# A change to a kernel

A Trainium2 kernel in raw Bass. Each change is traced through the code before it is run; then its result is given, and at the end why.

## The inputs

From the reference program:

~~~python
D_MODEL = 1024
BATCH = 1
SEQ = 512
DEPTH = 2
N_MIXERS = 2
N_A_LAYERS = (DEPTH + 1) // 2
N_B_LAYERS = DEPTH // 2
D_FF = 2816
CHUNK = 128
A_INNER = D_MODEL
A_GROUPS = 8
A_GROUP_DIM = A_INNER // A_GROUPS
B_HEADS = 16
B_HEAD_DIM = D_MODEL // B_HEADS
Q_BLOCK = 128
RMS_EPS = 1e-6
LN_EPS = 1e-5
kernel_name = "hybrid_gmlp_stickbreak_macaron"
_drawn_inputs = setup_inputs
def setup_inputs(seed: int = 0) -> dict:
    key = jax.random.key(seed)
    ks = jax.random.split(key, 16)
    f32 = jnp.float32
    def dense(k, shape, fan_in):
        return jax.random.normal(k, shape, f32) * (fan_in ** -0.5)
    x = jax.random.normal(ks[0], (BATCH, SEQ, D_MODEL), f32)
    norm_pre = 1.0 + 0.05 * jax.random.normal(ks[1], (DEPTH, 3, D_MODEL), f32)
    norm_post = 1.0 + 0.05 * jax.random.normal(ks[2], (DEPTH, 3, D_MODEL), f32)
    ffn_w_gate = dense(ks[3], (DEPTH, 2, D_MODEL, D_FF), D_MODEL)
    ffn_w_up = dense(ks[4], (DEPTH, 2, D_MODEL, D_FF), D_MODEL)
    ffn_w_down = dense(ks[5], (DEPTH, 2, D_FF, D_MODEL), D_FF)
    a_w_in = dense(ks[6], (N_A_LAYERS, D_MODEL, 2 * A_INNER), D_MODEL)
    a_ln_g = 1.0 + 0.05 * jax.random.normal(ks[7], (N_A_LAYERS, A_INNER), f32)
    a_w_s = dense(ks[8], (N_A_LAYERS, A_GROUPS, CHUNK, CHUNK), CHUNK)
    a_b_s = 1.0 + 0.1 * jax.random.normal(ks[9], (N_A_LAYERS, A_GROUPS, CHUNK), f32)
    a_w_out = dense(ks[10], (N_A_LAYERS, A_INNER, D_MODEL), A_INNER)
    b_w_qkv = dense(ks[11], (N_B_LAYERS, D_MODEL, 3 * D_MODEL), D_MODEL)
    b_w_o = dense(ks[12], (N_B_LAYERS, D_MODEL, D_MODEL), D_MODEL)
    return {"x": x, "norm_pre": norm_pre, "norm_post": norm_post,
            "ffn_w_gate": ffn_w_gate, "ffn_w_up": ffn_w_up, "ffn_w_down": ffn_w_down,
            "a_w_in": a_w_in, "a_ln_g": a_ln_g, "a_w_s": a_w_s, "a_b_s": a_b_s,
            "a_w_out": a_w_out, "b_w_qkv": b_w_qkv, "b_w_o": b_w_o}
def setup_inputs(seed=0):
    import zlib
    import numpy as np
    out = dict(_drawn_inputs(seed))
    spreads = {}
    factors = {}
    for name, (base, spread) in spreads.items():
        noise = np.random.default_rng([zlib.crc32(name.encode()), seed]).standard_normal(out[name].shape)
        drawn = base * np.exp(spread * noise) if base else spread * noise
        out[name] = __import__('jax').numpy.asarray(drawn.astype(out[name].dtype))
    for name, factor in factors.items():
        out[name] = (out[name] * factor).astype(out[name].dtype)
    return out
~~~

## The kernel

This version passes the check below. Parts that the changes do not touch are left out, as marked.

~~~python
from contextlib import ExitStack
import concourse.bass as bass
from concourse import mybir
from concourse.alu_op_type import AluOpType as ALU
ACT = mybir.ActivationFunctionType
F32 = mybir.dt.float32
F32R = mybir.dt.float32r
BF16 = mybir.dt.bfloat16
P = 128
DM = 1024
KC = DM // P
T = 512
TT = T // P
# ... lines 14 to 16 left out
G = 8
RMS_EPS = 1e-6
LN_EPS = 1e-5
HD = 64
# ... lines 21 to 37 stand in the diff
          b_w_qkv, b_w_o, out):
    ctx = ExitStack()
    with ctx:
        cursor = [(nc.sbuf_base + 31) // 32 * 32]
        def place(name, shape, dt=F32, at=None):
            n = (4 if dt != BF16 else 2)
            for d in shape[1:]:
                n *= d
            if at is None:
                at = cursor[0]
                cursor[0] += (n + 31) // 32 * 32
            return nc.alloc_sbuf_tensor_at(name, shape, dt, offset=at), at + n
        def sb(name, shape, dt=F32):
            return place(name, shape, dt)[0]
        h = sb("h", [P, KC, T])
        xn_hi = sb("xn_hi", [P, KC, T], F32R)
        xn_lo = sb("xn_lo", [P, KC, T], F32R)
# ... lines 55 to 62 stand in the diff
        ident = sb("ident", [P, P])
        ones = sb("ones", [P, P])
# ... lines 65 to 71 stand in the diff
        rstd = sb("rstd", [P, 2, TT])
        s_tok = sb("s_tok", [P, TT])
        e2 = sb("e2", [P, TT])
# ... lines 75 to 80 stand in the diff
        hid_lo, end_ffn = place("hid_lo", [P, NF, T], F32R, at=a1)
        u, a1 = place("u", [P, KC, T], at=after_m)
        v, a1 = place("v", [P, TT, DM], at=a1)
        y_hi, a1 = place("y_hi", [P, KC, T], F32R, at=a1)
        y_lo, a1 = place("y_lo", [P, KC, T], F32R, at=a1)
        wsT, a1 = place("wsT", [P, G, P], at=a1)
        bias_bc, a1 = place("bias_bc", [P, G, P], at=a1)
        vst, a1 = place("vst", [P, 40], at=a1)
        ws_raw, _ = place("ws_raw", [P, G, P], at=region)
# ... lines 90 to 114 stand in the diff
        g_loaded = sem("g_loaded")
        gm_loaded = sem("gm_loaded")
        const_ready = sem("const_ready")
        const2_ready = sem("const2_ready")
# ... lines 119 to 121 left out
        hi_ready = sem("hi_ready")
        lo_ready = sem("lo_ready")
        w_used = sem("w_used")
        acc_done = sem("acc_done")
        m_evac = sem("m_evac")
        msq_ready = sem("msq_ready")
        msum_done = sem("msum_done")
# ... lines 129 to 136 left out
        applied = sem("applied")
        h_ready = sem("h_ready")
        xhi_ready = sem("xhi_ready")
        xlo_ready = sem("xlo_ready")
# ... lines 141 to 144 left out
        silu_ready = sem("silu_ready")
        y_ready = sem("y_ready")
# ... lines 147 to 153 stand in the diff
        vn_ready = sem("vn_ready")
        ws_masked = sem("ws_masked")
# ... lines 156 to 159 left out
        sp_done = sem("sp_done")
        yt_ready = sem("yt_ready")
# ... lines 162 to 167 stand in the diff
        qk_lo_ready = sem("qk_lo_ready")
        z_ready = sem("z_ready")
        e_step = sem("e_step")
        pad_ready = sem("pad_ready")
        sp_ready = sem("sp_ready")
        sphi_ready = sem("sphi_ready")
        splo_ready = sem("splo_ready")
        loga_ready = sem("loga_ready")
        a_ready = sem("a_ready")
        ahi_ready = sem("ahi_ready")
        alo_ready = sem("alo_ready")
        o_ready = sem("o_ready")
        ohi_ready = sem("ohi_ready")
        olo_ready = sem("olo_ready")
# ... lines 182 to 185 left out
        def gain(pre, s, d):
            _, layer, j = SUBS[s]
            j = {"ffn": 2 * j, "gmlp": 1, "attn": 1}[SUBS[s][0]]
            at = (0 if pre else 6 * KC) + (layer if SUBS[s][0] != "attn" else 1) * 3 * KC + j * KC + d
# ... lines 190 to 195 stand in the diff
            for tt in range(TT):
                sp.dma_start(x_in[:, tt, :], x[0, tt * P:(tt + 1) * P, :]).then_inc(x_loaded, 16)
# ... lines 198 to 200 left out
            def load(n, par, src, view):
                if not (isinstance(n, int) and n < 2):
                    sp.wait_ge(lo_ready, n - 1)
                sp.dma_start(view(raw[:, par, :]), src).then_inc(raw_loaded[par], 16)
            def by_k(dst):
# ... lines 206 to 258 left out
            for tt in range(TT):
                sp.wait_ge(out_even, tt + 1)
                sp.wait_ge(out_odd, tt + 1)
                sp.dma_start(out[0, tt * P:(tt + 1) * P, :], o_tok[:, tt, :]).then_inc(stored, 16)
            sp.wait_ge(stored, 16 * TT)
        @block.gpsimd
        def _(pool):
            pool.memset(ident[:, :], 0.0).then_inc(const_ready, 1)
            pool.memset(ones[:, :], 1.0).then_inc(const_ready, 1)
            pool.memset(eps_col[:, 0:1], RMS_EPS).then_inc(const_ready, 1)
# ... lines 269 to 281 stand in the diff
                pool.tensor_tensor(sqa[:, :], m[:, 0, :], m[:, 2, :], ALU.add).then_inc(hsum_even, 1)
                for i, d in enumerate((4, 6)):
                    pool.wait_ge(hsq_ready, 8 * s + d + 1)
# ... lines 285 to 297 stand in the diff
                pre_sums(s)
                if kind == "gmlp":
                    pool.wait_ge(gm_loaded, 32)
# ... lines 301 to 314 stand in the diff
            def split(pair, par):
                for c in range(2):
                    split_unit(pair, par, c)
# ... lines 318 to 324 stand in the diff
            def pre_hi(s, d):
                act.wait_ge(h_ready, 8 * s + d + 1)
                act.activation(xn_hi[:, d, :], h[:, d, :], ACT.Copy, scale=gain(True, s, d)).then_inc(xhi_ready, 1)
            def pre_squares(s):
                for d in range(KC):
                    act.wait_ge(h_ready, 8 * s + d + 1)
                    act.activation(m[:, d, :], h[:, d, :], ACT.Square).then_inc(hsq_ready, 1)
            def pre_stat(s):
# ... lines 333 to 343 stand in the diff
                b = BASE[s]
                if s:
                    split_unit(b + 1, (b + 1) % 2, 0)
                for d in range(KC):
                    pre_hi(s, d)
                if s:
                    split_unit(b + 1, (b + 1) % 2, 1)
# ... lines 351 to 356 left out
            for s, (kind, _, _) in enumerate(SUBS):
# ... lines 358 to 381 left out
                if kind == "gmlp":
# ... lines 383 to 407 left out
                    act.activation(vst[:, 20:24], vst[:, 16:20], ACT.Sqrt, bias=eps_col[:, 1:2],
                                   scale=1.0 / DM).then_inc(ln_std, 1)
# ... lines 410 to 413 left out
                    def y_high(g):
                        act.wait_ge(ym_ready, g + 1)
                        act.activation(y_hi[:, g, :], yt[:, g % 2, :], ACT.Copy).then_inc(yhi_ready, 1)
# ... lines 417 to 426 left out
                    split(b + 10, b % 2)
# ... lines 428 to 491 stand in the diff
                post(s)
            for q in range(1, 2 * TT, 2):
                act.wait_ge(out_turned, q + 1)
                act.activation(o_tok[:, q // 2, T:2 * T], bank[q][:, :], ACT.Copy).then_inc(out_odd, 1)
        @block.vector
        def _(dve):
            def split_unit(pair, par, c):
                dve.wait_ge(hi_ready, 2 * pair + c + 1)
                dve.tensor_tensor(w_lo[:, 2 * par + c, :], raw[:, c, :], w_hi[:, 2 * par + c, :].bitcast(F32),
                                  ALU.subtract).then_inc(lo_ready, 1)
            def split(pair, par):
                split_unit(pair, par, 0)
                split_unit(pair, par, 1)
# ... lines 505 to 533 left out
            def post(s):
                for d in range(KC):
                    if d < KC - 1:
                        dve.wait_ge(acc_done, (KC - 1) * s + d + 1)
                    else:
                        dve.wait_ge(w_used, 2 * BASE[s + 1])
# ... lines 540 to 542 left out
                dve.scalar_tensor_tensor(out=s_tok[:, :], in0=bank[0][:, 0:TT], scalar=1.0 / DM, in1=e2[:, :],
                                         op0=ALU.mult, op1=ALU.add).then_inc(s_ready, 1)
                root(2 * s + 1)
# ... lines 546 to 551 stand in the diff
                    split_unit(b + 1, (b + 1) % 2, 0)
                    dve.wait_ge(bc_ready, 2 * s)
                    LAG = 3
# ... lines 555 to 560 stand in the diff
                else:
                    for d in range(KC):
                        pre_lo(s, d)
                pre_rest(s)
# ... lines 565 to 571 stand in the diff
            for d in range(KC):
                dve.wait_ge(turned, d + 2)
                dve.tensor_copy(h[:, d, :], bank[(d + 1) % KC][:, :]).then_inc(h_ready, 1)
# ... lines 575 to 577 left out
            for s, (kind, _, _) in enumerate(SUBS):
                b = BASE[s]
# ... lines 580 to 606 left out
                if kind == "gmlp":
# ... lines 608 to 655 left out
                    split(b + 10, b % 2)
# ... lines 657 to 729 stand in the diff
                post(s)
# ... lines 731 to 756 stand in the diff
                pe.matmul(dst[:, :], ones[:, :], diag[:, :, :].rearrange("p c t -> p (c t)"), start=True,
                          stop=True).then_inc(bc_ready, 1)
# ... lines 759 to 777 stand in the diff
                        last.then_inc(w_used, 2)
                    if hooks and k == 3:
# ... lines 780 to 789 stand in the diff
                split_ready(pair)
                par = pair % 2
                for c in range(2):
                    for kk in range(2):
                        k = 4 * half + 2 * c + kk
                        if arriving:
                            pe.wait_ge(xhi_ready, 8 * s + k + 1)
                            pe.wait_ge(xlo_ready, 8 * s + k + 1)
                        for tt in range(TT):
                            tk = slice(tt * P, (tt + 1) * P)
                            w = slice(kk * T, (kk + 1) * T)
                            last = passes(bank[4 + tt][:, :], xn_hi[:, k, tk], xn_lo[:, k, tk],
                                          w_hi[:, 2 * par + c, w], w_lo[:, 2 * par + c, w], k == 0, k == KC - 1)
                    last.then_inc(w_used, 1)
            def project_unit(par, c, x_hi, x_lo, start, bank_wait=None):
                for d in range(KC):
# ... lines 806 to 808 left out
                    last = passes(bank[d][:, :], w_hi[:, 2 * par + c, w], w_lo[:, 2 * par + c, w], x_hi, x_lo,
# ... lines 810 to 832 left out
            for s, (kind, _, _) in enumerate(SUBS):
# ... lines 834 to 861 left out
                if kind == "gmlp":
# ... lines 863 to 896 left out
                    for k in range(6):
                        if k % 2 == 0:
                            split_ready(b + 8 + k // 2)
# ... lines 900 to 902 left out
                    split_ready(b + 11)
                    pe.wait_ge(ylo_ready, KC)
                    project_last((b + 11) % 2, y_hi[:, 6:8, :], y_lo[:, 6:8, :])
                if kind == "attn":
# ... lines 907 to 972 stand in the diff
                            split_ready(b + 12 + k // 2)
                        project_unit((b + k // 2) % 2, k % 2, o_hi[:, k, :], o_lo[:, k, :], k == 0)
                    split_ready(b + 15)
                    project_last((b + 15) % 2, o_hi[:, 6:8, :], o_lo[:, 6:8, :])
                post_stats(s)
            pe.wait_ge(h_ready, 8 * NSUB + 8)
            for q in range(2 * TT):
                for c in range(4):
                    last = pe.transpose(bank[q][:, c * P:(c + 1) * P],
                                        h[:, 4 * (q % 2) + c, (q // 2) * P:(q // 2 + 1) * P], ident[:, :])
                last.then_inc(out_turned, 1)
# ... lines 984 to 1000 left out
~~~

## The check

Each version is built for the chip and then run in the instruction-level simulator with its race detector on. The run must end, and the outputs must be finite and agree with the reference within bounds. A version can fail by a data race, a semaphore race, a deadlock, NaN or inf, wrong values, a read of memory that it has not written, or a refusal by the build. The simulator fills memory that was never written with NaN and refuses most reads of bytes that still belong to an earlier tile. The race detector takes semaphore waits and drains, with what follows from them, as order. Queue order serves between TensorE's matmuls and transposes, except in the row-tile case below; on another engine it does not order a compute instruction's write after an earlier compute instruction's read, whatever the distance. It also counts as data races, when nothing orders them, two engines on one PSUM bank and 32-partition quadrant, reads included; two matmuls from different row tiles of one tiling mode into one bank and quadrant; and two Pool instructions in which different Q7 cores both read or both write the same 16 partitions, the cores being counted from each operand's start partition. A wait on an engine's compute instruction covers its earlier compute instructions. Most reads of SBUF or PSUM bytes last written under another tensor's name are refused, padding included.

## Change 1, to the kernel above

~~~diff
--- before.py
+++ after.py
@@ -21,17 +21,17 @@
 HEAD_PAIRS = 8
 QSCALE = HD ** -0.5
 MASKED = -1e30
-BW = [T - P * b for b in range(TT)]
-BOFF = [0, 512, 896, 1280]
-PAD0, PAD1 = 1152, 1280
+BQ = [0, 128, 256, 256]
+BOFF = [0, 512, 896, 1152]
+BPOS = [(0, 0), (1, 128), (2, 0), (2, 256)]
 AW = 1408
-MM_Q0 = [0, 128, 256, 256]
-MM_OFF = [0, 512, 896, 1152]
+PIECES = [(0, 512, 0, 512), (640, 1536, 512, 1408)]
 SUBS = [("ffn", 0, 0), ("gmlp", 0, 0), ("ffn", 0, 1), ("ffn", 1, 0), ("attn", 0, 0), ("ffn", 1, 1)]
 PAIRS = {"ffn": NF + NF // 2, "gmlp": 12, "attn": 16}
 BASE = [sum(PAIRS[k] for k, _, _ in SUBS[:s]) for s in range(len(SUBS) + 1)]
 NPAIR = BASE[-1]
 NSUB = len(SUBS)
+OWN_ADDS = 2
 def slots(pair):
     return 2 * (pair % 2), 2 * (pair % 2) + 1
 def build(nc, x, norm_pre, norm_post, w_gate, w_up, w_down, a_w_in, a_ln_g, a_w_s, a_b_s, a_w_out,
@@ -55,8 +55,9 @@
         raw = sb("raw", [P, 2, UNIT])
         w_hi = sb("w_hi", [P, 4, UNIT], F32R)
         w_lo = sb("w_lo", [P, 4, UNIT], F32R)
-        sq = sb("sq", [P, 2, T])
+        sqa_at = cursor[0]
         sqa = sb("sqa", [P, T])
+        sqb_at = cursor[0]
         sqb = sb("sqb", [P, T])
         diag = sb("diag", [P, TT, P])
         rbc = sb("rbc", [P, T])
@@ -65,7 +66,7 @@
         neg_tri = sb("neg_tri", [P, P], F32R)
         neg_ones = sb("neg_ones", [P, P], F32R)
         ident_bf = sb("ident_bf", [P, P], BF16)
-        mask_bf = sb("mask_bf", [P, P], BF16)
+        mask_bf = sb("mask_bf", [P, 2 * P], BF16)
         NG = 12 * KC + KC
         gcol = sb("gcol", [P, NG])
         std = sb("std", [P, 2, TT])
@@ -75,6 +76,7 @@
         eps_col = sb("eps_col", [P, 2])
         region = cursor[0]
         m, after_m = place("m", [P, KC, T], at=region)
+        sq, after_sq = place("sq", [P, KC, T], at=after_m)
         t1, a1 = place("t1", [P, 2, T], at=region)
         yf, _ = place("yf", [P, 2, T], at=a1)
         hid_hi, a1 = place("hid_hi", [P, NF, T], F32R, at=after_m)
@@ -90,25 +92,26 @@
         ut, a1 = place("ut", [P, 2, T], at=region + 4096)
         yt, a1 = place("yt", [P, 2, T], at=a1)
         vsq, _ = place("vsq", [P, DM], at=a1)
-        e_t, a1 = place("e_t", [P, AW], at=region)
-        p_hi, a1 = place("p_hi", [P, AW], F32R, at=a1)
-        p_lo, a1 = place("p_lo", [P, AW], F32R, at=a1)
-        assert a1 >= after_m
+        e_t, a1 = place("e_t", [P, 2, AW], at=region)
+        p_hi, a1 = place("p_hi", [P, 2, AW], F32R, at=a1)
+        p_lo, a1 = place("p_lo", [P, 2, AW], F32R, at=a1)
+        assert a1 >= after_sq
         o_hi, a1 = place("o_hi", [P, KC, T], F32R, at=a1)
         o_lo, a1 = place("o_lo", [P, KC, T], F32R, at=a1)
-        v_hi, a1 = place("v_hi", [P, TT, DM], F32R, at=a1)
-        v_lo, a1 = place("v_lo", [P, TT, DM], F32R, at=a1)
-        vp_hi, a1 = place("vp_hi", [P, TT, P], F32R, at=a1)
-        vp_lo, a1 = place("vp_lo", [P, TT, P], F32R, at=a1)
+        vt, a1 = place("vt", [P, TT, DM], at=a1)
         qk_hi, a1 = place("qk_hi", [P, 2, 2, T], F32R, at=a1)
-        qk_lo, end_attn = place("qk_lo", [P, 2, 2, T], F32R, at=a1)
-        qy = sq
+        qk_lo, a1 = place("qk_lo", [P, 2, 2, T], F32R, at=a1)
+        qy, end_attn = place("qy", [P, 2, T], at=a1)
+        vp_hi, _ = place("vp_hi", [P, TT, P], F32R, at=sqa_at)
+        vp_lo, _ = place("vp_lo", [P, TT, P], F32R, at=sqb_at)
         x_in, _ = place("x_in", [P, TT, DM], at=after_m)
         g_rows, _ = place("g_rows", [P, P], at=after_m + 16384)
         tri_f, _ = place("tri_f", [P, 4, P], at=after_m + 20480)
+        pre_root, _ = place("pre_root", [P, 1], at=after_m + 24576)
         o_tok, _ = place("o_tok", [P, TT, DM], at=after_m)
         assert max(end_ffn, end_attn) <= nc.sbuf_usable_end, (end_ffn, end_attn, nc.sbuf_usable_end)
-        bank = [ctx.enter_context(nc.psum_tensor(f"bank{i}", [P, T], F32)) for i in range(8)]
+        psum = ctx.enter_context(nc.psum_tensor("psum", [P, 8 * T], F32))
+        bank = [psum[:, i * T:(i + 1) * T] for i in range(8)]
         def sem(name):
             return ctx.enter_context(nc.semaphore(name))
         x_loaded = sem("x_loaded")
@@ -147,7 +150,6 @@
         hid_hi_ready = sem("hid_hi_ready")
         hid_lo_ready = sem("hid_lo_ready")
         v_ready = sem("v_ready")
-        vlo_ready = sem("vlo_ready")
         ln_step = sem("ln_step")
         ln_sq = sem("ln_sq")
         ln_std = sem("ln_std")
@@ -162,6 +164,7 @@
         ym_ready = sem("ym_ready")
         yhi_ready = sem("yhi_ready")
         ylo_ready = sem("ylo_ready")
+        vp_copied = sem("vp_copied")
         vp_ready = sem("vp_ready")
         qy_ready = sem("qy_ready")
         qk_hi_ready = sem("qk_hi_ready")
@@ -190,6 +193,7 @@
             return gcol[:, at:at + 1]
         def ffn_index(s):
             return sum(k == "ffn" for k, _, _ in SUBS[:s])
+        Z0 = [0, 3 * T]
         block = ctx.enter_context(nc.Block())
         @block.sync
         def _(sp):
@@ -269,13 +273,13 @@
             pool.memset(eps_col[:, 1:2], LN_EPS).then_inc(const_ready, 1)
             pool.memset(tri_f[:, 0, :], -1.0).then_inc(const_ready, 1)
             pool.memset(tri_f[:, 1, :], -1.0).then_inc(const_ready, 1)
-            pool.memset(tri_f[:, 2, :], MASKED).then_inc(const_ready, 1)
+            pool.memset(tri_f[:, 2:4, :], MASKED).then_inc(const_ready, 1)
             pool.wait_ge(const_ready, 7)
             pool.affine_select(out=ident[:, :], in_=ident[:, :], compare_op=ALU.not_equal, fill=1.0,
                                base=0, pattern=[[-1, P]], channel_multiplier=1).then_inc(const_ready, 1)
             pool.affine_select(out=tri_f[:, 0, :], in_=tri_f[:, 0, :], compare_op=ALU.is_ge, fill=0.0,
                                base=0, pattern=[[-1, P]], channel_multiplier=1).then_inc(const_ready, 1)
-            pool.affine_select(out=tri_f[:, 2, :], in_=tri_f[:, 2, :], compare_op=ALU.is_ge, fill=0.0,
+            pool.affine_select(out=tri_f[:, 3, :], in_=tri_f[:, 3, :], compare_op=ALU.is_ge, fill=0.0,
                                base=0, pattern=[[-1, P]], channel_multiplier=1).then_inc(const_ready, 1)
             def pre_sums(s):
                 pool.wait_ge(hsq_ready, 8 * s + 3)
@@ -285,13 +289,14 @@
                     pool.wait_ge(hsum_even, 3 * s + i + 1)
                     pool.tensor_tensor(sqa[:, :], sqa[:, :], m[:, d, :], ALU.add).then_inc(hsum_even, 1)
             def post(s):
-                pool.wait_ge(msq_ready, 8 * s + 2)
-                pool.tensor_tensor(sqa[:, :], sq[:, 0, :], sq[:, 1, :], ALU.add).then_inc(msum_done, 1)
-                for d in range(2, 7):
+                for i, d in enumerate(range(1, 5)):
                     pool.wait_ge(msq_ready, 8 * s + d + 1)
-                    pool.wait_ge(msum_done, 6 * s + d - 1)
-                    pool.tensor_tensor(sqa[:, :], sqa[:, :], sq[:, d % 2, :], ALU.add).then_inc(msum_done, 1)
-                for d in range(KC):
+                    if d == 1:
+                        pool.tensor_tensor(sqa[:, :], sq[:, 0, :], sq[:, 1, :], ALU.add).then_inc(msum_done, 1)
+                    else:
+                        pool.wait_ge(msum_done, 4 * s + i)
+                        pool.tensor_tensor(sqa[:, :], sqa[:, :], sq[:, d, :], ALU.add).then_inc(msum_done, 1)
+                for d in range(OWN_ADDS, KC):
                     pool.wait_ge(applied, 8 * s + d + 1)
                     pool.tensor_tensor(h[:, d, :], h[:, d, :], m[:, d, :], ALU.add).then_inc(h_ready, 1)
             for s, (kind, _, _) in enumerate(SUBS):
@@ -301,14 +306,31 @@
                     pool.affine_select(out=ws_raw[:, :, :], in_=ws_raw[:, :, :], compare_op=ALU.is_ge, fill=0.0,
                                        base=0, pattern=[[0, G], [-1, P]], channel_multiplier=1).then_inc(ws_masked, 1)
                 if kind == "attn":
-                    pool.wait_ge(vlo_ready, 2 * TT)
+                    b = BASE[s]
+                    def split_unit(pair, par, c):
+                        pool.wait_ge(hi_ready, 2 * pair + c + 1)
+                        pool.wait_ge(lo_ready, 2 * pair + c)
+                        pool.tensor_tensor(w_lo[:, 2 * par + c, :], raw[:, c, :], w_hi[:, 2 * par + c, :].bitcast(F32),
+                                           ALU.subtract).then_inc(lo_ready, 1)
                     def stage_v(p):
-                        pool.tensor_copy(vp_hi[:, :, :], v_hi[:, :, bass.ds(p * P, P)].bitcast(F32)).then_inc(vp_ready, 1)
-                        pool.tensor_copy(vp_lo[:, :, :], v_lo[:, :, bass.ds(p * P, P)].bitcast(F32)).then_inc(vp_ready, 1)
+                        pool.tensor_copy(diag[:, :, :], vt[:, :, bass.ds(p * P, P)]).then_inc(vp_copied, 1)
+                        pool.wait_ge(vp_copied, p + 1)
+                        pool.tensor_tensor(vp_hi[:, :, :], diag[:, :, :], diag[:, :, :], ALU.max).then_inc(vp_ready, 1)
+                        pool.wait_ge(vp_ready, 2 * p + 1)
+                        pool.tensor_tensor(vp_lo[:, :, :], diag[:, :, :], vp_hi[:, :, :].bitcast(F32),
+                                           ALU.subtract).then_inc(vp_ready, 1)
+                    def head_pair(p, par):
+                        for e in range(2):
+                            split_unit(p + (b + 8), (b + par) % 2, e)
+                        pool.wait_ge(o_ready, 2 * p + 2)
+                        stage_v(p + 1)
+                    pool.wait_ge(v_ready, 4 * TT)
                     stage_v(0)
-                    with pool.Fori(1, HEAD_PAIRS) as p:
-                        pool.wait_ge(o_ready, 2 * p)
-                        stage_v(p)
+                    with pool.Fori(0, 3) as i:
+                        head_pair(2 * i, 0)
+                        head_pair(2 * i + 1, 1)
+                    pool.wait_ge(o_ready, 14)
+                    stage_v(7)
                 post(s)
         @block.scalar
         def _(act):
@@ -318,7 +340,7 @@
             def split_unit(pair, par, c):
                 act.wait_ge(raw_loaded[c], 16 * pair + 16)
                 if not (isinstance(pair, int) and pair < 2):
-                    act.wait_ge(w_used, 2 * pair - 2)
+                    act.wait_ge(w_used, 2 * pair + (c - 3))
                 act.activation(w_hi[:, 2 * par + c, :], raw[:, c, :], ACT.Copy).then_inc(hi_ready, 1)
             def stat(t, scale, bias, src):
                 act.activation(std[:, t % 2, :], src, ACT.Sqrt, bias=bias, scale=scale).then_inc(std_ready, 1)
@@ -333,11 +355,10 @@
                 act.wait_ge(ss_ready, 2 * s + 1)
                 stat(2 * s, 1.0 / DM, eps_col[:, 0:1], bank[2][:, 0:TT])
             def post(s):
+                act.activation(pre_root[:, :], ones[:, 0:1], ACT.Sqrt)
                 for d in range(KC):
                     act.wait_ge(m_evac, 8 * s + d + 1)
-                    if d >= 2:
-                        act.wait_ge(msum_done, 6 * s + max(1, d - 2))
-                    act.activation(sq[:, d % 2, :], m[:, d, :], ACT.Square).then_inc(msq_ready, 1)
+                    act.activation(sq[:, d, :], m[:, d, :], ACT.Square).then_inc(msq_ready, 1)
                 act.wait_ge(s_ready, s + 1)
                 stat(2 * s + 1, 4.0 if SUBS[s][0] == "ffn" else 1.0, 0.0, s_tok[:, :])
             def boundary(s):
@@ -428,64 +449,68 @@
                     split(b + 11, (b + 11) % 2)
                     split(b + 12, b % 2)
                 if kind == "attn":
-                    def v_high(c):
+                    def v_out(c):
                         act.wait_ge(w_used, 2 * b + (4 if c == 0 else 10))
                         act.wait_ge(rstd_ready, 2 * s + 1)
                         for tt in range(TT):
-                            act.activation(v_hi[:, tt, c * T:(c + 1) * T], bank[4 + tt][:, :], ACT.Copy,
+                            act.activation(vt[:, tt, c * T:(c + 1) * T], bank[4 + tt][:, :], ACT.Copy,
                                            scale=rstd[:, 0, tt:tt + 1]).then_inc(v_ready, 1)
                     def qk_high(p, par, c):
                         act.wait_ge(qy_ready, 2 * p + c + 1)
                         act.activation(qk_hi[:, par, c, :], qy[:, c, :], ACT.Copy,
                                        scale=QSCALE if c == 0 else 1.0).then_inc(qk_hi_ready, 1)
-                    def head_keep(n):
+                    def keep_exp(n, e):
                         act.wait_ge(z_ready, n + 1)
-                        if not (isinstance(n, int) and n == 0):
-                            act.wait_ge(alo_ready, n)
-                        for i in range(TT):
-                            act.activation(e_t[:, BOFF[i]:BOFF[i] + BW[i]], bank[i][:, P * i:T], ACT.Abs).then_inc(e_step, 1)
-                        act.wait_ge(e_step, 8 * n + 4)
-                        act.activation(e_t[:, 0:PAD0], e_t[:, 0:PAD0], ACT.Exp, scale=-1.0).then_inc(e_step, 1)
-                        act.activation(e_t[:, PAD1:AW], e_t[:, PAD1:AW], ACT.Exp, scale=-1.0).then_inc(e_step, 1)
-                        act.wait_ge(e_step, 8 * n + 6)
-                        act.activation(e_t[:, 0:PAD0], e_t[:, 0:PAD0], ACT.Ln, bias=ones[:, 0:1]).then_inc(e_step, 1)
-                        act.activation(e_t[:, PAD1:AW], e_t[:, PAD1:AW], ACT.Ln, bias=ones[:, 0:1]).then_inc(e_step, 1)
-                    def head_weights(n):
+                        if not (isinstance(n, int) and n < 2):
+                            act.wait_ge(alo_ready, n - 1)
+                        for p0, p1, s0, s1 in PIECES:
+                            act.activation(e_t[:, e, s0:s1], psum[:, Z0[e] + p0:Z0[e] + p1], ACT.Abs).then_inc(e_step, 1)
+                        act.wait_ge(e_step, 4 * n + 2)
+                        act.activation(e_t[:, e, :], e_t[:, e, :], ACT.Exp, scale=-1.0).then_inc(e_step, 1)
+                    def keep_ln(n, e):
+                        act.wait_ge(e_step, 4 * n + 3)
+                        act.activation(e_t[:, e, :], e_t[:, e, :], ACT.Ln, bias=ones[:, 0:1]).then_inc(e_step, 1)
+                    def weights(n, e):
                         act.wait_ge(loga_ready, n + 1)
-                        for i in range(TT):
-                            act.activation(e_t[:, BOFF[i]:BOFF[i] + BW[i]], bank[i][:, P * i:T], ACT.Exp).then_inc(a_ready, 1)
+                        for p0, p1, s0, s1 in PIECES:
+                            act.activation(e_t[:, e, s0:s1], psum[:, Z0[e] + p0:Z0[e] + p1], ACT.Exp).then_inc(a_ready, 1)
                     def head_out(n, p, e):
                         act.wait_ge(o_ready, n + 1)
                         rows = slice(HD * e, HD * e + HD)
-                        act.activation(o_hi[rows, bass.ds(p, 1), :], bank[6 + e][rows, :].rearrange("p (a n) -> p a n", a=1),
+                        act.activation(o_hi[rows, bass.ds(p, 1), :], bank[6][rows, :].rearrange("p (a n) -> p a n", a=1),
                                        ACT.Copy).then_inc(ohi_ready, 1)
-                    def head_pair(p, par, more):
-                        head_keep(2 * p)
-                        head_weights(2 * p)
-                        head_out(2 * p, p, 0)
-                        head_keep(2 * p + 1)
-                        if more:
-                            qk_high(p + 1, 1 - par, 0)
-                        head_weights(2 * p + 1)
-                        if more:
-                            qk_high(p + 1, 1 - par, 1)
-                            split(p + (b + 7), (b + 7 + par) % 2)
-                        head_out(2 * p + 1, p, 1)
-                    v_high(0)
+                    def head_pair(p, par, more, last=False):
+                        for e in range(2):
+                            n = 2 * p + e
+                            if not (last and e):
+                                keep_exp(n + 1, 1 - e)
+                            weights(n, e)
+                            if not (last and e):
+                                keep_ln(n + 1, 1 - e)
+                            if more:
+                                qk_high(p + 2, par, e)
+                                split_unit(p + (b + 8), (b + par) % 2, e)
+                            head_out(n, p, e)
+                    v_out(0)
                     split(b + 3, (b + 3) % 2)
                     qk_high(0, 0, 0)
                     qk_high(0, 0, 1)
                     split(b + 4, b % 2)
                     split(b + 5, (b + 5) % 2)
-                    v_high(1)
+                    v_out(1)
                     split(b + 6, b % 2)
+                    keep_exp(0, 0)
+                    keep_ln(0, 0)
+                    qk_high(1, 1, 0)
+                    qk_high(1, 1, 1)
+                    split(b + 7, (b + 7) % 2)
                     head_pair(0, 0, True)
                     head_pair(1, 1, True)
                     with act.Fori(1, 3) as i:
                         head_pair(2 * i, 0, True)
                         head_pair(2 * i + 1, 1, True)
-                    head_pair(6, 0, True)
-                    head_pair(7, 1, False)
+                    head_pair(6, 0, False)
+                    head_pair(7, 1, False, last=True)
                     split(b + 14, b % 2)
                     split(b + 15, (b + 15) % 2)
                     split(b + 16, b % 2)
@@ -546,6 +571,9 @@
             def apply(s, d):
                 dve.scalar_tensor_tensor(out=m[:, d, :], in0=m[:, d, :], scalar=gain(False, s, d),
                                          in1=bank[1][:, :], op0=ALU.mult, op1=ALU.mult).then_inc(applied, 1)
+            def add_own(s, d):
+                dve.wait_ge(applied, 8 * s + d + 1)
+                dve.tensor_tensor(h[:, d, :], h[:, d, :], m[:, d, :], ALU.add).then_inc(h_ready, 1)
             def boundary(s):
                 b = BASE[s]
                 if s:
@@ -555,6 +583,8 @@
                     for d in range(KC + LAG):
                         if d < KC:
                             apply(s - 1, d)
+                        if d < OWN_ADDS:
+                            add_own(s - 1, d)
                         if d >= LAG:
                             pre_lo(s, d - LAG)
                     split_unit(b + 1, (b + 1) % 2, 1)
@@ -565,7 +595,7 @@
             dve.wait_ge(const_ready, 10)
             dve.tensor_copy(neg_tri[:, :], tri_f[:, 0, :]).then_inc(const2_ready, 1)
             dve.tensor_copy(neg_ones[:, :], tri_f[:, 1, :]).then_inc(const2_ready, 1)
-            dve.tensor_copy(mask_bf[:, :], tri_f[:, 2, :]).then_inc(const2_ready, 1)
+            dve.tensor_copy(mask_bf[:, :], tri_f[:, 2:4, :].rearrange("p a n -> p (a n)")).then_inc(const2_ready, 1)
             dve.tensor_copy(ident_bf[:, :], ident[:, :]).then_inc(const2_ready, 1)
             dve.wait_ge(turned, 1)
             dve.tensor_copy(gcol[:, 0:NG], bank[0][:, 0:NG]).then_inc(gains_ready, 1)
@@ -657,73 +687,65 @@
                     split(b + 11, (b + 11) % 2)
                     split(b + 12, b % 2)
                 if kind == "attn":
-                    def v_low(c):
-                        for tt in range(TT):
-                            dve.wait_ge(v_ready, 2 * TT + TT * c + tt + 1)
-                            dve.scalar_tensor_tensor(
-                                out=v_lo[:, tt, c * T:(c + 1) * T], in0=bank[4 + tt][:, :], scalar=rstd[:, 0, tt:tt + 1],
-                                in1=v_hi[:, tt, c * T:(c + 1) * T].bitcast(F32), op0=ALU.mult,
-                                op1=ALU.subtract).then_inc(vlo_ready, 1)
-                    def qk_low(p, par, c, at):
-                        dve.tensor_tensor(qy[:, c, :], bank[at + c][:, :], rbc[:, :], ALU.mult).then_inc(qy_ready, 1)
+                    def qk_low(p, par, c, src):
+                        dve.tensor_tensor(qy[:, c, :], src[:, :], rbc[:, :], ALU.mult).then_inc(qy_ready, 1)
                         dve.wait_ge(qk_hi_ready, 2 * p + c + 1)
                         dve.scalar_tensor_tensor(
                             out=qk_lo[:, par, c, :], in0=qy[:, c, :], scalar=QSCALE if c == 0 else 1.0,
                             in1=qk_hi[:, par, c, :].bitcast(F32), op0=ALU.mult, op1=ALU.subtract).then_inc(qk_lo_ready, 1)
-                    def head_keep(n):
-                        dve.wait_ge(e_step, 8 * n + 8)
-                        for i in range(TT):
-                            cols = slice(BOFF[i], BOFF[i] + BW[i])
-                            dve.scalar_tensor_tensor(out=e_t[:, cols], in0=bank[i][:, P * i:T], scalar=0.0,
-                                                     in1=e_t[:, cols], op0=ALU.max, op1=ALU.add).then_inc(sp_ready, 1)
-                        dve.wait_ge(sp_ready, 4 * n + 4)
-                        if not (isinstance(n, int) and n == 0):
-                            dve.wait_ge(o_ready, n)
-                        dve.tensor_copy(p_hi[:, :], e_t[:, :]).then_inc(sphi_ready, 1)
+                    def keep(n, e):
+                        dve.wait_ge(e_step, 4 * n + 4)
+                        for p0, p1, s0, s1 in PIECES:
+                            dve.scalar_tensor_tensor(out=e_t[:, e, s0:s1], in0=psum[:, Z0[e] + p0:Z0[e] + p1], scalar=0.0,
+                                                     in1=e_t[:, e, s0:s1], op0=ALU.max, op1=ALU.add).then_inc(sp_ready, 1)
+                        dve.wait_ge(sp_ready, 2 * n + 2)
+                        if not (isinstance(n, int) and n < 2):
+                            dve.wait_ge(o_ready, n - 1)
+                        dve.tensor_copy(p_hi[:, e, :], e_t[:, e, :]).then_inc(sphi_ready, 1)
                         dve.wait_ge(sphi_ready, n + 1)
-                        dve.tensor_tensor(p_lo[:, :], e_t[:, :], p_hi[:, :].bitcast(F32), ALU.subtract).then_inc(splo_ready, 1)
-                    def head_weights(n):
-                        dve.wait_ge(a_ready, 4 * n + 4)
-                        dve.tensor_copy(p_hi[:, :], e_t[:, :]).then_inc(ahi_ready, 1)
+                        dve.tensor_tensor(p_lo[:, e, :], e_t[:, e, :], p_hi[:, e, :].bitcast(F32),
+                                          ALU.subtract).then_inc(splo_ready, 1)
+                    def weights(n, e):
+                        dve.wait_ge(a_ready, 2 * n + 2)
+                        dve.tensor_copy(p_hi[:, e, :], e_t[:, e, :]).then_inc(ahi_ready, 1)
                         dve.wait_ge(ahi_ready, n + 1)
-                        dve.tensor_tensor(p_lo[:, :], e_t[:, :], p_hi[:, :].bitcast(F32), ALU.subtract).then_inc(alo_ready, 1)
+                        dve.tensor_tensor(p_lo[:, e, :], e_t[:, e, :], p_hi[:, e, :].bitcast(F32),
+                                          ALU.subtract).then_inc(alo_ready, 1)
                     def head_out(n, p, e):
                         dve.wait_ge(ohi_ready, n + 1)
                         rows = slice(HD * e, HD * e + HD)
-                        dve.tensor_tensor(o_lo[rows, bass.ds(p, 1), :], bank[6 + e][rows, :].rearrange("p (a n) -> p a n", a=1),
+                        dve.tensor_tensor(o_lo[rows, bass.ds(p, 1), :], bank[6][rows, :].rearrange("p (a n) -> p a n", a=1),
                                           o_hi[rows, bass.ds(p, 1), :].bitcast(F32), ALU.subtract).then_inc(olo_ready, 1)
-                    def head_pair(p, par, more):
-                        head_keep(2 * p)
-                        head_weights(2 * p)
-                        head_out(2 * p, p, 0)
-                        head_keep(2 * p + 1)
-                        if more:
-                            dve.wait_ge(w_used, 2 * p + (2 * b + 11))
-                            qk_low(p + 1, 1 - par, 0, 4)
-                        head_weights(2 * p + 1)
-                        if more:
-                            dve.wait_ge(w_used, 2 * p + (2 * b + 12))
-                            qk_low(p + 1, 1 - par, 1, 4)
-                            split(p + (b + 7), (b + 7 + par) % 2)
-                        head_out(2 * p + 1, p, 1)
-                    dve.memset(e_t[:, PAD0:PAD1], 0.0).then_inc(pad_ready, 1)
-                    v_low(0)
+                    def head_pair(p, par, more, last=False):
+                        for e in range(2):
+                            n = 2 * p + e
+                            weights(n, e)
+                            if not (last and e):
+                                keep(n + 1, 1 - e)
+                            if more:
+                                dve.wait_ge(w_used, 2 * p + (2 * b + 13 + e))
+                                qk_low(p + 2, par, e, bank[7])
+                            head_out(n, p, e)
                     split(b + 3, (b + 3) % 2)
                     dve.wait_ge(w_used, 2 * b + 6)
-                    qk_low(0, 0, 0, 0)
-                    qk_low(0, 0, 1, 0)
+                    qk_low(0, 0, 0, bank[0])
+                    qk_low(0, 0, 1, bank[1])
                     split(b + 4, b % 2)
                     split(b + 5, (b + 5) % 2)
-                    v_low(1)
                     split(b + 6, b % 2)
-                    dve.wait_ge(pad_ready, 1)
+                    keep(0, 0)
+                    dve.wait_ge(w_used, 2 * b + 12)
+                    qk_low(1, 1, 0, bank[3])
+                    qk_low(1, 1, 1, bank[7])
+                    split(b + 7, (b + 7) % 2)
                     head_pair(0, 0, True)
                     head_pair(1, 1, True)
                     with dve.Fori(1, 3) as i:
                         head_pair(2 * i, 0, True)
                         head_pair(2 * i + 1, 1, True)
-                    head_pair(6, 0, True)
-                    head_pair(7, 1, False)
+                    head_pair(6, 0, False)
+                    head_pair(7, 1, False, last=True)
+                    dve.wait_ge(lo_ready, 2 * b + 28)
                     split(b + 14, b % 2)
                     split(b + 15, (b + 15) % 2)
                     split(b + 16, b % 2)
@@ -731,26 +753,26 @@
             dve.wait_ge(bc_ready, 2 * NSUB)
             for d in range(KC):
                 apply(NSUB - 1, d)
+                if d < OWN_ADDS:
+                    add_own(NSUB - 1, d)
             for q in range(0, 2 * TT, 2):
                 dve.wait_ge(out_turned, q + 1)
                 dve.tensor_copy(o_tok[:, q // 2, 0:T], bank[q][:, :]).then_inc(out_even, 1)
         @block.tensor
         def _(pe):
-            def passes(dst, a_hi, a_lo, b_hi, b_lo, start, stop, skip=False):
-                pe.matmul(dst, a_hi, b_hi, start=start, stop=False, skip_group_check=skip)
-                pe.matmul(dst, a_hi, b_lo, start=False, stop=False, skip_group_check=skip)
-                return pe.matmul(dst, a_lo, b_hi, start=False, stop=stop, skip_group_check=skip)
+            def passes(dst, a_hi, a_lo, b_hi, b_lo, start, stop):
+                pe.matmul(dst, a_hi, b_hi, start=start, stop=False)
+                pe.matmul(dst, a_hi, b_lo, start=False, stop=False)
+                return pe.matmul(dst, a_lo, b_hi, start=False, stop=stop)
             def split_ready(pair):
                 pe.wait_ge(lo_ready, 2 * pair + 2)
-            def ss(t, dst, first, second):
-                for tt in range(TT):
-                    pe.matmul(dst[:, tt:tt + 1], first[:, tt * P:(tt + 1) * P], ones[:, 0:1], start=tt == 0,
-                              stop=False, skip_group_check=True)
-                if t % 2:
-                    pe.wait_ge(msq_ready, 8 * (t // 2) + 8)
-                for tt in range(TT):
-                    last = pe.matmul(dst[:, tt:tt + 1], second[:, tt * P:(tt + 1) * P], ones[:, 0:1], start=False,
-                                     stop=True, skip_group_check=True)
+            def ss(t, dst, parts):
+                for i, part in enumerate(parts):
+                    if t % 2 and i:
+                        pe.wait_ge(msq_ready, 8 * (t // 2) + 5 + i)
+                    for tt in range(TT):
+                        last = pe.matmul(dst[:, tt:tt + 1], part[:, tt * P:(tt + 1) * P], ones[:, 0:1],
+                                         start=i == 0 and tt == 0, stop=i == len(parts) - 1, skip_group_check=True)
                 last.then_inc(ss_ready, 1)
             def broadcast(t, dst):
                 pe.wait_ge(diag_ready, t + 1)
@@ -759,19 +781,25 @@
             def pre_ss(s):
                 pe.wait_ge(hsum_even, 3 * s + 3)
                 pe.wait_ge(hsum_odd, 3 * s + 3)
-                ss(2 * s, bank[2], sqa, sqb)
+                ss(2 * s, bank[2], [sqa, sqb])
             def post_stats(s):
-                pe.wait_ge(msum_done, 6 * s + 6)
-                ss(2 * s + 1, bank[0], sqa, sq[:, 1, :])
+                pe.wait_ge(msum_done, 4 * s + 4)
+                ss(2 * s + 1, bank[0], [sqa, sq[:, 5, :], sq[:, 6, :], sq[:, 7, :]])
                 broadcast(2 * s + 1, bank[1])
             def columns_pair(s, par, pair, at, arriving=False, hooks=False):
                 split_ready(pair)
                 for k in range(KC):
-                    for c in range(2):
-                        if arriving and c == 0:
-                            pe.wait_ge(xhi_ready, 8 * s + k + 1)
-                            pe.wait_ge(xlo_ready, 8 * s + k + 1)
-                        w = slice(k * P, (k + 1) * P)
+                    w = slice(k * P, (k + 1) * P)
+                    if arriving:
+                        pe.wait_ge(xhi_ready, 8 * s + k + 1)
+                        for c in range(2):
+                            pe.matmul(bank[at + c][:, :], w_hi[:, 2 * par + c, w], xn_hi[:, k, :], start=k == 0, stop=False)
+                            pe.matmul(bank[at + c][:, :], w_lo[:, 2 * par + c, w], xn_hi[:, k, :], start=False, stop=False)
+                        pe.wait_ge(xlo_ready, 8 * s + k + 1)
+                        for c in range(2):
+                            last = pe.matmul(bank[at + c][:, :], w_hi[:, 2 * par + c, w], xn_lo[:, k, :], start=False,
+                                             stop=k == KC - 1)
+                    for c in range(0 if arriving else 2):
                         last = passes(bank[at + c][:, :], w_hi[:, 2 * par + c, w], w_lo[:, 2 * par + c, w],
                                       xn_hi[:, k, :], xn_lo[:, k, :], k == 0, k == KC - 1)
                     if k == KC - 1:
@@ -780,10 +808,10 @@
                         pre_ss(s)
                     if hooks and k == 6:
                         broadcast(2 * s, bank[3])
-            def column_unit(par, c, at):
+            def column_unit(par, c, dst):
                 for k in range(KC):
                     w = slice(k * P, (k + 1) * P)
-                    last = passes(bank[at + c][:, :], w_hi[:, 2 * par + c, w], w_lo[:, 2 * par + c, w],
+                    last = passes(dst[:, :], w_hi[:, 2 * par + c, w], w_lo[:, 2 * par + c, w],
                                   xn_hi[:, k, :], xn_lo[:, k, :], k == 0, k == KC - 1)
                 last.then_inc(w_used, 1)
             def tokens_pair(s, pair, half, arriving):
@@ -907,66 +935,77 @@
                     tokens_pair(s, b, 0, True)
                     tokens_pair(s, b + 1, 1, True)
                     columns_pair(s, b % 2, b + 2, 0, hooks=True)
-                    pe.wait_ge(vlo_ready, TT)
+                    pe.wait_ge(v_ready, 3 * TT)
                     tokens_pair(s, b + 3, 0, False)
                     tokens_pair(s, b + 4, 1, False)
-                    pe.wait_ge(vlo_ready, 2 * TT)
                     pe.wait_ge(const2_ready, 4)
                     pe.wait_ge(rbc_ready, s + 1)
                     def scores(n, e, par):
-                        if not (isinstance(n, int) and n == 0):
-                            pe.wait_ge(a_ready, 4 * n)
+                        if not (isinstance(n, int) and n < 2):
+                            pe.wait_ge(a_ready, 2 * n - 2)
                         rows = slice(HD * e, HD * e + HD)
                         for i in range(TT):
                             keys = slice(P * i, P * i + P)
-                            q = slice(MM_Q0[i], T)
+                            q = slice(BQ[i], T)
+                            at, col = BPOS[i]
+                            dst = bank[3 * e + at][:, col:col + T - BQ[i]]
                             k_hi, k_lo = qk_hi[rows, par, 1, keys], qk_lo[rows, par, 1, keys]
                             q_hi, q_lo = qk_hi[rows, par, 0, q], qk_lo[rows, par, 0, q]
-                            pe.matmul(bank[i][:, q], k_hi, q_hi, start=True, stop=False)
-                            pe.matmul(bank[i][:, P * i:P * i + P], ident_bf[:, :], mask_bf[:, :], start=False,
-                                      stop=False, skip_group_check=True)
-                            pe.matmul(bank[i][:, q], k_hi, q_lo, start=False, stop=False)
-                            last = pe.matmul(bank[i][:, q], k_lo, q_hi, start=False, stop=True)
+                            pe.matmul(dst, k_hi, q_hi, start=i < 3, stop=False, skip_group_check=i == 3)
+                            pe.matmul(dst[:, 0:P * (1 + (i == 3))], ident_bf[:, :], mask_bf[:, P * (i < 3):2 * P],
+                                      start=False, stop=False, skip_group_check=True)
+                            pe.matmul(dst, k_hi, q_lo, start=False, stop=False, skip_group_check=i == 3)
+                            last = pe.matmul(dst, k_lo, q_hi, start=False, stop=True, skip_group_check=i == 3)
                         last.then_inc(z_ready, 1)
-                    def log_weights(n):
+                    def log_weights(n, e):
                         pe.wait_ge(splo_ready, n + 1)
                         for i in range(TT):
+                            at, col = BPOS[i]
                             for c in range(i, TT):
-                                cols = slice(MM_OFF[c], MM_OFF[c] + T - MM_Q0[c])
+                                dst = bank[3 * e + at][:, col + BQ[c] - BQ[i]:col + T - BQ[i]]
                                 lhs = neg_tri if c == i else neg_ones
                                 for part in (p_hi, p_lo):
-                                    last = pe.matmul(bank[i][:, MM_Q0[c]:T], lhs[:, :], part[:, cols], start=False,
+                                    last = pe.matmul(dst, lhs[:, :], part[:, e, BOFF[c]:BOFF[c] + T - BQ[c]], start=False,
                                                      stop=True, skip_group_check=True)
                         last.then_inc(loga_ready, 1)
                     def weighted(n, p, e):
                         pe.wait_ge(alo_ready, n + 1)
                         pe.wait_ge(vp_ready, 2 * p + 2)
-                        if not (isinstance(n, int) and n < 2):
-                            pe.wait_ge(olo_ready, n - 1)
+                        if not (isinstance(n, int) and n == 0):
+                            pe.wait_ge(olo_ready, n)
                         for i in range(TT):
-                            cols = slice(MM_OFF[i], MM_OFF[i] + T - MM_Q0[i])
-                            last = passes(bank[6 + e][:, MM_Q0[i]:T], vp_hi[:, i, :], vp_lo[:, i, :],
-                                          p_hi[:, cols], p_lo[:, cols], i == 0, i == TT - 1)
+                            cols = slice(BOFF[i], BOFF[i] + T - BQ[i])
+                            last = passes(bank[6][:, BQ[i]:T], vp_hi[:, i, :], vp_lo[:, i, :],
+                                          p_hi[:, e, cols], p_lo[:, e, cols], i == 0, i == TT - 1)
                         last.then_inc(o_ready, 1)
-                    def head_pair(p, par, more):
-                        pe.wait_ge(qk_lo_ready, 2 * p + 2)
+                    def head_pair(p, par, more, last=False):
                         for e in range(2):
-                            scores(2 * p + e, e, par)
+                            n = 2 * p + e
+                            if not (last and e):
+                                if e:
+                                    pe.wait_ge(qk_lo_ready, 2 * p + 4)
+                                scores(n + 1, 1 - e, par if e == 0 else 1 - par)
+                            log_weights(n, e)
                             if more:
                                 if e == 0:
-                                    split_ready(p + (b + 5))
-                                if not (isinstance(p, int) and p == 0):
-                                    pe.wait_ge(qy_ready, 2 * p + e + 1)
-                                column_unit((b + 5 + par) % 2, e, 4)
-                            log_weights(2 * p + e)
-                            weighted(2 * p + e, p, e)
+                                    split_ready(p + (b + 6))
+                                pe.wait_ge(qy_ready, 2 * p + 4 + e)
+                                column_unit((b + par) % 2, e, bank[7])
+                            weighted(n, p, e)
+                    pe.wait_ge(qk_lo_ready, 2)
+                    scores(0, 0, 0)
+                    split_ready(b + 5)
+                    pe.wait_ge(v_ready, 4 * TT)
+                    column_unit((b + 5) % 2, 0, bank[3])
+                    column_unit((b + 5) % 2, 1, bank[7])
+                    pe.wait_ge(qy_ready, 4)
                     head_pair(0, 0, True)
                     head_pair(1, 1, True)
                     with pe.Fori(1, 3) as i:
                         head_pair(2 * i, 0, True)
                         head_pair(2 * i + 1, 1, True)
-                    head_pair(6, 0, True)
-                    head_pair(7, 1, False)
+                    head_pair(6, 0, False)
+                    head_pair(7, 1, False, last=True)
                     pe.wait_ge(olo_ready, 2 * HEAD_PAIRS)
                     for k in range(6):
                         if k % 2 == 0:
~~~

### Trace

1. Hunks in order.
- Constants: `BQ`, `BPOS`, `PIECES`, `OWN_ADDS` replace the old offsets.
- SBUF: `sq` becomes [P, KC, T] at `after_m`. `vp_hi`/`vp_lo` lie on `sqa`/`sqb`. `e_t`, `p_hi`, `p_lo` are doubled. `vt` replaces `v_hi`/`v_lo`. `qy` and `pre_root` are new.
- PSUM: one tensor, `bank` being slices of it.
- Pool: wider mask, four-step `post`, `split_unit`, new `stage_v`.
- ACT: earlier `w_used` wait, `pre_root`, pipelined heads.
- DVE: `add_own`, pipelined heads.
- PE: `ss` with parts, reordered `columns_pair`, heads in banks 0-2 and 3-5, output in bank 6, projections in bank 7.

2. Space. m and sq take 32768 B. e_t, p_hi, p_lo take 3·11264 = 33792 B, so `assert a1 >= after_sq` holds. Adding o 32768, vt 16384, qk 16384 and qy 4096 gives 103424 B from region. The FFN ends at 16384+2·45056 = 106496 B and still sets the maximum. The persistent part shrinks by 4096-256 B.

3. Score layout. Blocks sit at bank 0 0:512, bank 1 128:512, bank 2 0:256 and bank 2 256:512. `PIECES` map psum 0:512 to 0:512 and 640:1536 to 512:1408, which is 384+256+256 = 896 columns, matching BOFF 512, 896, 1152. For e=1, Z0 = 1536, which is bank 3. A ScalarE or VectorE read over two banks is supported on TRN2.

4. Does block 3 without `start` add to stale data? The i=2 matmul has start=True and clears the bits of the whole bank (the Trainium skill, PSUM page). Columns 256:512 are untouched until i=3, so its first matmul overwrites. Its mask covers `dst[:, 0:256]` with `mask_bf[:, 0:256]`: 128 fully masked columns, then the triangle. i<3 uses 128:256. `tri_f[:, 2:4]` is memset, and only index 3 is selected. const_ready still reaches 7+3 = 10.

5. Padding without the memset: z = -1e30 gives Abs 1e30, Exp 0, Ln(1) = 0 and max(z,0)+0 = 0. The padded p is finite zero, and its later Exp gives 0. `log_weights` for i=1, c=2 targets columns 256:512 of bank 1, queries 256:512: correct.

6. Bank reuse. `scores(n)` waits `a_ready, 2*n - 2`, so both Exp pieces of head n-2 are done; DVE's reads precede them through splo and loga. For n=0, bank 2's stat read and bank 3's broadcast precede rbc_ready, and qk_lo_ready 2 releases banks 0 and 1. For n=1, v_ready 16 frees banks 4-7 and qy_ready 4 frees bank 3. v_ready starts at 8 from gmlp, as the old `2 * TT + TT * c + tt + 1` shows, so 12 and 16 are right.

7. Row tiles: scores with K=64 at row 0 go only to banks 0-2, and at row 64 only to banks 3-5. No two row tiles of one mode meet in a bank.

8. Bank 7: `column_unit` for (p, e) waits qy_ready 2p+4+e. The previous reader is (p+1, 1) with count 2p+4 when e=0, and (p+2, 0) with count 2p+5 when e=1. Both match. After pair b+5, w_used is 2b+12; the column unit raises it to 2p+2b+13+e, the value in DVE's wait and also ACT's 2(p+b+8)+e-3.

9. Is `qy` overwritten while DVE's own earlier read is open? DVE's w_used wait follows PE's wait on qy_ready 2p+4+e, an instruction issued after the older low read; a wait on it covers that read. For p=1's preload, PE had waited qk_lo_ready 2 first. `qk_hi[par]` is rewritten only after the column unit, which PE issues after `scores(2p+1)`: closed.

10. e_t and p. `keep_exp(n)` waits alo_ready n-1, so head n-2 has finished reading. `keep(n)` waits o_ready n-1 before p_hi, so weighted(n-2) is finished. `weights` on DVE waits a_ready 2n+2, which follows loga and PE's reads. e_step per head is 2+1+1 = 4, and the waits 4n+2, 4n+3, 4n+4 fit. Heads 0 and 1 skip the waits on fresh halves; the old m readers precede z_ready through hsum. Bank 6: `olo_ready, n` precedes weighted(n), closing both readers.

11. Pool staging. `diag` was last read by PE's broadcast before w_used 2b+10, hence before v_ready 16. Copy, max and subtract are separated by vp_copied p+1 and vp_ready 2p+1. The next copy waits o_ready 2p+2, which PE raised after vp_ready 2p+2, so Pool's own reads are over. `sqa`/`sqb` were read by `pre_ss` before the same w_used. `post` writes `sqa` afresh after the projections. The F32R output of max is a computed write like the other splits; both inputs are SBUF.

12. lo_ready has two incrementers. Pool waits `lo_ready, 2 * pair + c` before each unit, starting from DVE's pair b+7. Pool covers p=0..5, pairs b+8..b+13, as ACT does. DVE resumes after 2b+28 = 2(b+14). Ordered, with no gap.

13. h_ready has two incrementers as well. DVE issues apply 0, add 0, apply 1, add 1, apply 2. Pool begins with applied 8s+3, which is apply 2, and that covers DVE's earlier adds. Counts stay in order, and Square overwrites m[0] only after the add that read it.

14. Deadlock run. ACT does keep_exp(0), keep_ln(0), qk_high(1); DVE does keep(0), waits 2b+12, then qk_low(1). PE runs scores(0) and both b+5 units without needing either, then waits qy_ready 4. First trip: scores(1), log_weights(0), unit b+6 (split before), weighted(0). ACT: z 2, loga 1, qy 5, w_used 2b+13, o_ready 1. DVE: a_ready 2, e_step 8, w_used 2b+13, ohi 1. No cycle. A middle trip, p=3, uses pair b+9, split by Pool at p=1. Trip p=6 needs qk_lo_ready 16, produced at p=5. The last trip skips head 16 on ACT, DVE and PE. stage_v(7) waits o_ready 14, reached at p=6.

15. `sq` over hid_hi chunks 0-7: Square follows m_evac, which follows acc_done in the last projection; the analogous printed last projections use only the last two chunks. The FFN lines are left out. In gmlp it covers `u`, consumed before projection.

16. `pre_root` has no wait of its own: can it hit a live byte? In attn it is region+40960, inside o_hi[:, 3]. ACT has just passed `split(b + 16)`, w_used 2b+30, meaning pairs through b+14 are used, hence k≤5. In gmlp it falls in v[:, 2], long consumed at w_used 2b+22. In the FFN it falls in hid_hi chunk 12; the preceding split is unseen, though boundary's start at b+1 implies pair b was split earlier. Later hid_hi is rewritten before it is read.

17. Post sums: msum gives 4 per sublayer, sqa holding squares 0..4, and `ss` adds 5, 6, 7 after msq_ready 8s+6, +7, +8. Every square is counted once. Bank 0 is evacuated before msum 4s+4. In `columns_pair` all three products remain, start on the first and stop on the last. The new ACT wait 2·pair+c-3 equals the release of unit c of pair-2.

18. Forecast: no fault follows from the printed lines. The riskiest access is ScalarE's unguarded `pre_root` write over live tensors, closed in attn by `act.wait_ge(w_used, 2 * pair + (c - 3))` in the preceding split. Residual risk lies in the omitted FFN lines and builder checks on the F32R max. The version is expected to pass.

Verdict before the run: it passes the check (chance of passing: 80 in 100).

### Result

The version was refused by the build.

~~~text
AssertionError: tensor_tensor on nc.gpsimd: max with in0 dt.float32, in1 dt.float32 and out dt.float32r has no Pool-engine datapath: with a floating-point out the Pool engine runs only pow, or add, subtract and mult on floating-point inputs (neuron-cc: NCC_IBIR766 "the Pool engine only supports pow/add/subtract/mult for float TensorTensor", or NCC_IXCG966 / NCC_IXCG083 when in0 is a 32- or 64-bit integer); use nc.vector.tensor_tensor
  line 1037, in kernel: build(nc, *args)
  line 268, in build: @block.gpsimd
  line 328, in _: stage_v(0)
  line 318, in stage_v: pool.tensor_tensor(vp_hi[:, :, :], diag[:, :, :], diag[:, :, :], ALU.max).then_inc(vp_ready, 1)
~~~

## Trying a fix

The build stops at the first `stage_v(0)`: the Pool engine has no datapath for `ALU.max` with two float32 inputs and a float32r output. Change 1 brought it in as the rounding write of `vp_hi` from `diag`, and step 11 accepted it. Max of a value with itself only passes the value, so a repair can supply an identity among add, subtract and mult. `ones`, filled by Pool before `const_ready` 7, gives it through mult. `ones` is [P, P] and `diag` holds TT such blocks, so TT multiplies cover it, with the increment on the last so that `vp_ready` stays at two per pair. Moving the rounding to `nc.vector` would alter the DVE order. The other printed Pool `tensor_tensor` calls use add or subtract.

~~~diff
--- before.py
+++ after.py
@@ -316,5 +316,7 @@
                         pool.tensor_copy(diag[:, :, :], vt[:, :, bass.ds(p * P, P)]).then_inc(vp_copied, 1)
                         pool.wait_ge(vp_copied, p + 1)
-                        pool.tensor_tensor(vp_hi[:, :, :], diag[:, :, :], diag[:, :, :], ALU.max).then_inc(vp_ready, 1)
+                        for c in range(TT):
+                            last = pool.tensor_tensor(vp_hi[:, c, :], diag[:, c, :], ones[:, :], ALU.mult)
+                        last.then_inc(vp_ready, 1)
                         pool.wait_ge(vp_ready, 2 * p + 1)
                         pool.tensor_tensor(vp_lo[:, :, :], diag[:, :, :], vp_hi[:, :, :].bitcast(F32),
~~~

Mult on float inputs is among the operations the message allows, and multiplying by 1.0 keeps each value before the float32r rounding. The wait on the last multiply covers the earlier three, so the subtract and PE still see complete blocks at the same counts. No space is added, and all operands start at partition 0. The build stopped early, so a fault in the later ACT, DVE or PE code, or in left-out lines, may still show. Chance of passing: 73 in 100.

The patched version passed the check.

The run confirms that the build accepts `ALU.mult` here and that the whole version passes; it was not run on a chip. The patch cures the fault for the check. The message allows pow too, so the identity did not have to be sought among add, subtract and mult alone. It keeps Pool's staging, `diag` and both `vp_ready` counts per pair, and gives up one whole-tile operation for TT multiplies. No other printed line needs the same mending. Nothing tested the hunks of change 1 singly.

## Why change 1 failed

The rule comes from the build's message: with a floating-point output, the Pool engine's `tensor_tensor` has only pow, or add, subtract and mult on floating-point inputs. Before the change, Pool staged V with `tensor_copy` alone, and its printed `tensor_tensor` calls in `pre_sums` and `post` used `ALU.add`, so no printed Pool `tensor_tensor` broke the rule.

On a chip. The build refuses this version, so no program exists and nothing reaches a chip.

The trace in hindsight. Step 11 went wrong. It passed the line with "The F32R output of max is a computed write like the other splits; both inputs are SBUF." That looked at memory and output dtype, and took the ALU operation for granted. The likeness to the other splits was also false: the printed splits that use `tensor_tensor` do it with `ALU.subtract`, and no other printed Pool `tensor_tensor` uses max.

The printed code showed the line as the odd one out: add in `pre_sums` and `post`, subtract in the new `split_unit` and for `vp_lo`, and max only for `vp_hi`. That contrast alone does not prove a refusal, since the rule comes from the message, but it marks the operation as unproven.

Step 18 did mention "builder checks on the F32R max" as residual risk, yet called the `pre_root` write the riskiest access and forecast a pass. The patched version keeps that write and passes. The score layout of steps 3 and 4 and the `lo_ready` counts of step 12 hold and stand unchanged in it.

To carry over. When a change adds a Pool `tensor_tensor` with a floating-point output, check the ALU operation as well as the memory and dtypes: by the build's message, only pow, or add, subtract and mult on floating-point inputs, are accepted there.
